# A change to a kernel

A Trainium2 kernel in raw Bass. Each change is traced through the code before it is run; then its result is given, and at the end why.

## The inputs

From the reference program:

~~~python
D_MODEL = 1024
BATCH = 1
SEQ = 512
DEPTH = 1
N_MIXERS = 2
N_ATTN_LAYERS = (DEPTH + N_MIXERS - 1) // N_MIXERS
N_FOURIER_LAYERS = DEPTH // N_MIXERS
N_DIFF_HEADS = 8
DIFF_HEAD_DIM = D_MODEL // N_DIFF_HEADS // 2
DIFF_V_DIM = 2 * DIFF_HEAD_DIM
Q_BLOCK = 128
N_FOURIER_GROUPS = 4
FOURIER_GROUP_DIM = D_MODEL // N_FOURIER_GROUPS
N_EXPERT_GROUPS = 4
EXPERTS_PER_GROUP = 4
N_EXPERTS = N_EXPERT_GROUPS * EXPERTS_PER_GROUP
EXPERT_TOP_K = 2
D_EXPERT = D_MODEL // 2
N_ADA = 6
ADA_INIT_SCALE = 0.5
EPS = 1e-6
DEPTH_2 = 2
N_ATTN_HEADS = 8
HEAD_DIM = D_MODEL // 16
ATTN_DIM = N_ATTN_HEADS * HEAD_DIM
FORGET_BIAS_MEAN = 3.0
POOL_WINDOWS = (2, 4, 8, 16)
N_POOL_GROUPS = len(POOL_WINDOWS)
POOL_GROUP_DIM = D_MODEL // 8
POOL_DIM = N_POOL_GROUPS * POOL_GROUP_DIM
EVEN_IN_DIM = 3 * ATTN_DIM + N_ATTN_HEADS + POOL_DIM
EVEN_MIX_DIM = ATTN_DIM + POOL_DIM
CONV_DIM = D_MODEL
CONV_WIDTH = 31
D_FF = 2816
FFN_CONV_WIDTH = 3
N_EVEN = (DEPTH_2 + 1) // 2
def setup_inputs(seed=0):
    out = dict(first_inputs(seed))
    for name, value in second_inputs(seed + 1).items():
        if name != "x":
            out[name + "_2"] = value
    return out
def setup_inputs(seed=0):
    import zlib
    import numpy as np
    out = dict(_drawn_inputs(seed))
    spreads = {}
    factors = {'norm_mix': 5.969,
     'norm_ffn': 4.306,
     'attn_lam_q1': 200.0,
     'attn_lam_k1': 53.16,
     'attn_lam_q2': 8.0,
     'attn_lam_k2': 8.0,
     'attn_subln': 6.316,
     'router_group_b': 8.0,
     'router_expert_b': 8.0,
     'even_q_norm_g_2': 6.118,
     'even_k_norm_g_2': 4.964,
     'odd_dw_b_2': 3.254,
     'odd_ln_b_2': 6.627,
     'ffn_conv_b_2': 3.172}
    for name, (base, spread) in spreads.items():
        noise = np.random.default_rng([zlib.crc32(name.encode()), seed]).standard_normal(out[name].shape)
        drawn = base * np.exp(spread * noise) if base else spread * noise
        out[name] = __import__('jax').numpy.asarray(drawn.astype(out[name].dtype))
    for name, factor in factors.items():
        out[name] = (out[name] * factor).astype(out[name].dtype)
    return out
~~~

## The kernel

This version passes the check below. Parts that the changes do not touch are left out, as marked.

~~~python
from contextlib import ExitStack
import concourse.bass as bass
from concourse import mybir
F32 = mybir.dt.float32
F32R = mybir.dt.float32r
I32 = mybir.dt.int32
U32 = mybir.dt.uint32
ALU = mybir.AluOpType
ACT = mybir.ActivationFunctionType
AX = mybir.AxisListType
P = 128
T = 512
NT = T // P
D = 1024
KC = D // P
H = 8
# ... lines 17 to 22 left out
FC = FF // P
WIN = (2, 4, 8, 16)
TAPS = 31
SLOTS = 4
AHEAD = 2
RING = 12
# ... lines 29 to 31 left out
PHASE = 56
MEAN = 6
EPS = 1e-6
BIG = 1e30
LAST_FIRST = [KC - 1, KC - 2] + list(range(KC - 2))
# ... lines 37 to 45 stand in the diff
SPREAD_AFTER = {15: 4, 16: 5, 18: 6, 19: 7}
OUT_BANKS = (3, 5, 1, 7, 3, 5, 1, 7)
OUT_EARLY = {22: ((0, 4), (1, 4)), 23: ((0, 5), (1, 5)), 24: ((0, 0), (1, 0), (2, 4)), 25: ((0, 1), (1, 1), (2, 5)),
             26: ((2, 0), (2, 1), (0, 6), (1, 6)), 27: ((2, 6), (0, 2), (1, 2), (2, 2)),
             28: ((3, 4), (3, 5), (3, 0), (3, 1)), 29: ((0, 7), (1, 7), (2, 7), (3, 6)), 30: ((3, 2), (3, 7))}
class Cols:
    def __init__(self, widths):
        self.at, self.n = {}, 0
        for name, w in widths:
            self.at[name] = (self.n, w)
            self.n += w
    def __getitem__(self, name):
        a, w = self.at[name]
# ... lines 59 to 67 left out
class Stream:
    def __init__(self, sem, name, src, raw, hi, lo, loaded=None, before=0):
        self.src, self.raw, self.hi, self.lo = src, raw, hi, lo
        self.loaded = [sem(f"{name}_loaded{s}") for s in range(SLOTS)] if loaded is None else loaded
        self.before = before
        self.hi_done = sem(f"{name}_hi_done")
        self.lo_done = sem(f"{name}_lo_done")
        self.used = sem(f"{name}_used")
    def load(self, sp, i, c, src_i=None):
        s = c % SLOTS
        j = i if src_i is None else src_i
        src = self.src[j:j + 1, s] if isinstance(j, int) else self.src[bass.ds(j, 1), s]
        sp.wait_ge(self.lo_done, i * SLOTS + (c + 1))
        sp.dma_start(self.raw[:, s, :], src).then_inc(self.loaded[s], 16)
    def split_hi(self, act, i, c):
        s = c % SLOTS
        act.wait_ge(self.loaded[s], i * 16 + (self.before + 16 * (c // SLOTS + 1)))
        act.wait_ge(self.used, i * SLOTS + (c + 1))
        act.activation(self.hi[:, s, :], self.raw[:, s, :], ACT.Copy).then_inc(self.hi_done, 1)
    def split_lo(self, dve, i, c):
        s = c % SLOTS
        dve.wait_ge(self.hi_done, i * SLOTS + (c + 1))
        dve.tensor_tensor(self.lo[:, s, :], self.raw[:, s, :], self.hi[:, s, :].bitcast(F32),
                          ALU.subtract).then_inc(self.lo_done, 1)
# ... lines 92 to 98 left out
class ExpertStream:
    def __init__(self, sem, src, ring, hi, lo, loaded):
        self.src, self.ring, self.hi, self.lo = src, ring, hi, lo
        self.loaded = loaded
        self.hi_done = sem("m_hi_done")
        self.lo_done = sem("m_lo_done")
        self.used = sem("m_used")
    def load(self, sp, base, i, c):
        sp.wait_ge(self.lo_done, base + (c + 1))
        src = self.src[i:i + 1, c] if isinstance(i, int) else self.src[bass.ds(i, 1), c]
        sp.dma_start(self.ring[:, c], src).then_inc(self.loaded[c][0], 16)
    def split_hi(self, act, base, lap, c):
        loaded, before = self.loaded[c % RING]
        act.wait_ge(loaded, lap * 16 + (before + 16 * (c // RING + 1)))
        act.wait_ge(self.used, base + (c + 1))
        act.activation(self.hi[c % PARTS_M], self.ring[:, c % RING], ACT.Copy).then_inc(self.hi_done, 1)
    def split_lo(self, dve, base, c):
        dve.wait_ge(self.hi_done, base + (c + 1))
        dve.tensor_tensor(self.lo[c % PARTS_M], self.ring[:, c % RING], self.hi[c % PARTS_M].bitcast(F32),
                          ALU.subtract).then_inc(self.lo_done, 1)
# ... lines 119 to 124 left out
def build(nc, a, out):
    ctx = ExitStack()
    with ctx:
        def sb(name, shape, dt=F32, stack=ctx):
            return stack.enter_context(nc.sbuf_tensor(name, shape, dt))
        def sem(name):
            return ctx.enter_context(nc.semaphore(name))
# ... lines 132 to 183 left out
        with ExitStack() as st:
# ... lines 185 to 198 left out
            r_kept = const[:, CONST["before"].start:CONST["before"].start + T]
            sel = const[:, CONST["before"].start:CONST["dist"].stop].rearrange("p (h c) -> p h c", h=H)
            pt2 = sb("pt2", [P, 2, NT, P], stack=st)
            fl = sb("fl", [P, 5, NT * H], stack=st)
            cq, fix16 = o_std, o_r.rearrange("p t h -> p (t h)").rearrange("p (n c) -> p n c", n=2)
            gain_q = o_ssq[:, 0, 0:1]
        with ExitStack() as st:
            gv_hi = sb("gv_hi", [P, FC, T], F32R, stack=st)
            gv_lo = sb("gv_lo", [P, FC, T], F32R, stack=st)
# ... lines 208 to 222 stand in the diff
                pos_of = sb("pos_of", [P, 2, NT, NE], stack=st2)
                first_of = sb("first_of", [P, NT, P], F32R, stack=st2)
                pos_first = sb("pos_first", [P, P], stack=st2)[:, 0:NT]
                sb("h_tok_at", [P, KC * T - 2 * NT * NE * (FIELDS + 1) - T - P], stack=st2)
                h_tok = sb("h_tok", [P, NT, D], stack=st2)
            y_tok = sb("y_tok", [P, 2, NT, D], stack=st)
            e_x0 = sb("e_x0", [P, D], stack=st)
# ... lines 230 to 266 left out
        ps = ctx.enter_context(nc.psum_tensor("ps", [P, 8, T], F32))
        SSQ, RB = 7, 6
# ... lines 269 to 287 left out
        def C(name, i=0, w=None):
            s = CONST[name]
            return const[:, s] if w is None else const[:, s.start + i:s.start + i + w]
        def PR(name, i=0, w=None):
            s = PARAM[name]
            return param[:, s] if w is None else param[:, s.start + i:s.start + i + w]
        def PR_at(name, i, per=1, off=0):
            s = PARAM[name]
            at = i * per + (s.start + off)
            return param[:, at:at + 1] if isinstance(i, int) else param[:, bass.ds(at, 1)]
        sa = Stream(sem, "a", a["w_a"], raw, w_hi, w_lo)
        def sems(names):
            return [sem(n) for n in names.split()]
        in_const, in_x, in_x1, in_param, in_c = sems("in_const in_x in_x1 in_param in_c")
        in_ada = [sem(f"in_ada{f}") for f in range(KC)]
        in_late = [sem(f"in_late{s}") for s in range(SLOTS)]
        sb_ = Stream(sem, "b", a["w_b"], raw, w_hi, w_lo, in_late, 16 * KC)
        fetched = [sem(f"fetched{s}") for s in range(2)]
        sm = ExpertStream(sem, a["w_m"], ring, [w_hi[:, s] for s in range(SLOTS)] + [m_hi[:, s] for s in range(PARTS_M - SLOTS)],
# ... lines 307 to 309 left out
        ones_done, cond_done = sems("ones_done cond_done")
        ada_step, mod_done, rb_copied = sems("ada_step mod_done rb_copied")
        late_done = sem("late_done")
        x_new, sq_done, sq_free = sems("x_new sq_done sq_free")
        std_done, rstd_done, rms_step, rb_done = sems("std_done rstd_done rms_step rb_done")
        t_done, hhi_done, hlo_done = sems("t_done hhi_done hlo_done")
        acc_free, v_mm, v_out = sems("acc_free v_mm v_out")
        lam_step, lam_mm, lam_e = sems("lam_step lam_mm lam_e")
        hd_ready, s_ready, s_free, nm_ready, exp_ready = sems("hd_ready s_ready s_free nm_ready exp_ready")
        r_ready, c_ready, a_ready = sems("r_ready c_ready a_ready")
        tr_ready, pt_ready, o_ready, o_copied, o_squared = sems("tr_ready pt_ready o_ready o_copied o_squared")
        o_std_done, o_r_done, o_scaled, o_tr = sems("o_std_done o_r_done o_scaled o_tr")
        h_turned, h_tok_done, shift_done, h_stored, router_mm = sems("h_turned h_tok_done shift_done h_stored router_mm")
        wr_step, bias_mm, gain_diag_done, shift_in, std_split = sems("wr_step bias_mm gain_diag_done shift_in std_split")
        route, route_sel, route_exp, rounds_done = sems("route route_sel route_exp rounds_done")
        onehot_done, slots_done, slot_idx, iota_done, idx_ready = sems("onehot_done slots_done slot_idx iota_done idx_ready")
        first_turned, first_hi, first_lo = lam_mm, bias_mm, wr_step
        e_turned, e_hi_done, e_lo_done = sems("e_turned e_hi_done e_lo_done")
        silu_done, hid_done, hid_turned, hid_hi_done, hid_lo_done = sems(
            "silu_done hid_done hid_turned hid_hi_done hid_lo_done")
        y_evicted, scattered, y_free, y_added, y_turned = sems("y_evicted scattered y_free y_added y_turned")
        y_loaded = in_ada
        out_sem = sem("out_sem")
        w2_in, b_sq, b_ms, b_ln, b_rt, qk_new = sems("w2_in b_sq b_ms b_ln b_rt qk_new")
        v2_done, zeroed, u2_done = sems("v2_done zeroed u2_done")
        wf_hi_done, f_mm, f_copied = lam_e, v_mm, cond_done
        wf_done = sem("wf_done")
        f_step, f_exp = sems("f_step f_exp")
        negc_done, glu_zero = ones_done, rb_copied
        sel_done = sem("sel_done")
        c_stored, c_spread = in_c, y_loaded
        win_step, mix_step, mixed_done, pool_mm = sems("win_step mix_step mixed_done pool_mm")
        g_ck, g_nck, g_s, g_free, g_nm, g_exp, g_r, g_p = sems(
            "g_ck g_nck g_s g_free g_nm g_exp g_r g_p")
        g_tr, g_pt, g_o, g_hi, g_lo = sems("g_tr g_pt g_o g_hi g_lo")
# ... lines 345 to 351 stand in the diff
        @block.sync
        def _(sp):
            sp.dma_start(cond[:], a["c"]).then_inc(in_c, 16)
            sp.dma_start(x[:, 0:KC // 2], a["x"][0]).then_inc(in_x, 16)
# ... lines 356 to 358 left out
            for f in range(KC):
                sp.dma_start(ada[:, f], a["ada_a"][f]).then_inc(in_ada[f], 16)
                if f < SLOTS:
                    sa.load(sp, 0, f)
# ... lines 363 to 383 left out
            sp.dma_start(shift_read[:], s_dram.broadcast_to([P, D])).then_inc(shift_in, 16)
# ... lines 385 to 415 left out
            sp.dma_start(w_pool[:], a["w_pool"]).then_inc(w2_in, 16)
            sp.dma_start(w_f[:], a["w_f"]).then_inc(w2_in, 16)
            def spread_neg_c(h):
                if h >= 4:
                    sp.wait_ge(g_free, 2 * NT * (h // 2 - 1))
                sp.dma_start(nck[:, h % 4], c_dram[h:h + 1].broadcast_to([P, T])).then_inc(c_spread[h % 4], 16)
            for c in range(SLOTS, 5 * SLOTS):
                sb_.load(sp, c // SLOTS, c % SLOTS)
                if c == Q2 + 4 + SLOTS:
                    sp.wait_ge(negc_done, 1 + 1)
                    sp.dma_start(c_dram, negc[0:H]).then_inc(c_stored, 16)
                    sp.wait_ge(c_stored, 16 + 16)
                    for h in range(1, 4):
# ... lines 429 to 435 stand in the diff
                sp.wait_ge(x_new, 6 * KC + n + 1)
                sp.dma_start(out[:, m], x[:, m]).then_inc(out_sem, 16)
            sp.wait_ge(out_sem, 16 * KC)
        @block.scalar
        def _(act):
            norm = [0]
            def rms_square(n, j, k, ready=None, src=x, sem=x_new):
                if j == 0:
                    sqrt_table()
                if ready is not None:
                    act.wait_ge(sem, ready + j + 1)
                act.wait_ge(sq_free, KC * n + j + 1)
                act.activation(tmp[:, j % 4], src[:, k], ACT.Square).then_inc(sq_done, 1)
            def squares_of_both(ready):
                for j, k in enumerate(LAST_FIRST):
                    act.wait_ge(x_new, ready + j + 1)
                    act.wait_ge(sq_free, KC * 2 + max(4, 2 * j - 2))
                    act.activation(tmp[:, j % 4], x[:, k], ACT.Square).then_inc(sq_done, 1)
            def sqrt_table():
                act.activation(scrap[:, 0:1], ones[:, 0:1], ACT.Sqrt)
            def rms_squares(n, ready=None, src=x, order=range(KC), sem=x_new):
                for j, k in enumerate(order):
                    rms_square(n, j, k, ready, src, sem)
            def gained_hi(k, f, ready):
                act.wait_ge(x_new, ready + k + 1)
                act.activation(h_hi[:, k], x[:, k], ACT.Copy, scale=PR("ffn_norm", f * KC + k, 1)).then_inc(hhi_done, 1)
# ... lines 462 to 471 left out
            def rms_std(n):
                act.wait_ge(sq_free, 4 + KC * (n + 1))
                act.activation(std, ps[:, sum_bank(n), 0:P], ACT.Sqrt, bias=C("eps"), scale=1.0 / D).then_inc(std_done, 1)
            def hi_parts(at, bias=None, after={}):
                for k in range(KC):
                    act.wait_ge(t_done, at + k + 1)
                    if bias is None:
                        ins = act.activation(h_hi[:, k], tmp[:, k % 4], ACT.Copy)
                    else:
                        ins = act.activation(h_hi[:, k], tmp[:, k % 4], ACT.Identity, bias=bias(k))
                    ins.then_inc(hhi_done, 1)
# ... lines 483 to 490 left out
            for k in range(KC):
# ... lines 492 to 494 left out
                act.activation(tmp[:, k % 4], x[:, k], ACT.Square).then_inc(sq_done, 1)
# ... lines 496 to 498 left out
            for k in range(KC):
                act.wait_ge(t_done, k + 1)
                act.activation(h_hi[:, k], tmp[:, k % 4], ACT.Identity, bias=mod[:, k:k + 1]).then_inc(hhi_done, 1)
                sa.split_hi(act, 0, k + 1)
            def stage_bias(h):
                if h >= 2:
                    act.wait_ge(s_free, NT * (h - 1))
                act.activation(hd_bias[:, h % 2], C("dist"), ACT.Copy, scale=C("slope", h, 1)).then_inc(hd_ready, 1)
# ... lines 507 to 512 left out
            for b in range(2 * NT):
# ... lines 514 to 518 left out
                act.activation(v[:, t, n * T:(n + 1) * T], ps[:, b], ACT.Copy).then_inc(v_out, 1)
# ... lines 520 to 525 left out
            def exps(g, half):
                act.wait_ge(nm_ready, g + 1)
                act.activation(at_p[:, g % 2 * 2 + half], at_p[:, g % 2 * 2 + half], ACT.Exp,
                               bias=at_nm[:, g % 2, half:half + 1],
# ... lines 530 to 547 left out
            def o_hi(h):
                act.wait_ge(o_tr, h + 1)
                act.activation(h_hi[:, h], ps[:, o_bank(h)], ACT.Copy, scale=subln[:, 0:1]).then_inc(hhi_done, 1)
# ... lines 551 to 599 left out
            for t in range(NT):
                act.wait_ge(h_turned, t + 1)
                act.activation(h_tok[:, t].rearrange("p (b c) -> p b c", b=2), ps[:, turned_at(t):turned_at(t) + 2], ACT.Copy,
                               scale=r_tok[:, t:t + 1]).then_inc(h_tok_done, 1)
# ... lines 604 to 683 left out
            def ln_qk(i, key):
                act.wait_ge(b_ms, 2 * i + key + 1)
                bank = SSQ if i else 2 + key
                act.activation(sq2[:, key], ps[:, bank], ACT.Ln, bias=C("eps")).then_inc(b_ln, 1)
            def exp_qk(i, key):
                act.wait_ge(b_ln, 2 * i + key + 1)
                act.activation(sq2[:, key], sq2[:, key], ACT.Exp, scale=-0.5).then_inc(b_rt, 1)
            def evict_u(i):
                sb_.multiplied(act, 0, U2 + 3 * i)
                act.activation(u2[:, i, 16:], ps[:, 1], ACT.Copy).then_inc(u2_done, 1)
            def pooled_hi(g):
                act.wait_ge(pool_mm, g + 1)
                act.activation(a_hi[:, NG + g], ps[:, SSQ], ACT.Copy, scale=PR("pool_scale", g, 1)).then_inc(hhi_done, 1)
            def first_neg_c():
                act.wait_ge(g_ck, 1)
                act.activation(nck[:, 0], ps[:, 0], ACT.Copy).then_inc(g_nck, 1)
# ... lines 700 to 711 left out
            def g_out_hi(both):
                i, q = both // NT, both % NT
                act.wait_ge(g_o, both + 1)
                act.activation(a_hi[:, i, q * P:(q + 1) * P], ps[:, RB, 0:P], ACT.Copy).then_inc(g_hi, 1)
            act.wait_ge(f_step, 2)
            act.activation(fl[:, 2], fl[:, 1], ACT.Exp, scale=-1.0).then_inc(f_exp, 1)
# ... lines 718 to 732 left out
            for g in range(GSTEPS):
                i, t = g // 8, g % 8
                more = i + 1 < H // 2
# ... lines 736 to 767 left out
            def ffn_act(f, n, t_at, i0, c0):
                rms_std(n)
                sb_.split_hi(act, i0, c0 + AHEAD)
                def up(it, first):
                    for c in range(SLOTS):
# ... lines 773 to 777 left out
                        act.activation(tmp[:, c], ps[:, c], ACT.Identity,
                                       scale=PR_at("ffn_w", it, 6, 3 * p + (f * 2 + val) * 3 * FC + 2),
                                       bias=PR_at("ffn_b", it, 2, p + (f * 2 + val) * FC)).then_inc(tap0, 1)
                        if val:
# ... lines 782 to 784 left out
                            at = slice(p, p + 1) if first else bass.ds(it * 2 + p, 1)
                            act.activation(gv_hi[:, at], tmp[:, c:c + 1], ACT.Copy).then_inc(ghi_done, 1)
                up(0, True)
                with act.Fori(1, 2 * FC // SLOTS) as it:
                    up(it, False)
                last = FC if f == 0 else FC - AHEAD
                i1, c1 = i0 + 2 * FC // SLOTS, c0
                with act.Fori(0, FC // SLOTS) as it:
                    for c in range(SLOTS):
                        sb_.split_hi(act, it + i1, c1 + c + AHEAD)
                for c in range(FC // SLOTS * SLOTS, last):
                    sb_.split_hi(act, i1, c1 + c + AHEAD)
            ffn_act(0, 4, 3 * KC, 6, 0)
            rms_squares(5, ready=4 * KC, order=LAST_FIRST)
# ... lines 799 to 832 stand in the diff
            for k in range(KC):
                act.wait_ge(t_done, 5 * KC + k + 1)
                act.activation(act_out[:, k], tmp[:, k % 4], ACT.Silu, bias=PR("ln_b", k, 1)).then_inc(ln_silu, 1)
                act.wait_ge(ln_silu, k + 1)
                act.activation(c_hi[:, k], act_out[:, k], ACT.Copy).then_inc(hhi_done, 1)
# ... lines 838 to 840 left out
        def _(pe):
            def rms_sum(n, k, src=None):
                pe.wait_ge(sq_done, KC * n + k + 1)
                sum_of(tmp[:, k % 4] if src is None else src[:, k], 0, k == 0, k == KC - 1, bank=sum_bank(n))
            def sum_of(sq, at, first, end, by=None, bank=SSQ):
# ... lines 846 to 849 left out
            def spread(rows, bank):
                for t in range(NT):
                    last = pe.matmul(ps[:, bank, t * P:(t + 1) * P], C("pick", t * P, P), rows, start=True, stop=True,
                                     skip_group_check=True)
# ... lines 854 to 867 left out
            def parts_made(k, at):
                pe.wait_ge(hlo_done, at + k + 1)
# ... lines 870 to 983 left out
            pe.matmul(ps[:, RB, LAM_AT:LAM_AT + 2], ones[0:DH, :], lam_prod[0:DH, :], start=True, stop=True,
                      skip_group_check=True).then_inc(lam_mm, 1)
# ... lines 986 to 1075 left out
            def slots_of(made):
                pe.wait_ge(onehot_done, made)
                for b in range(2 * NT):
                    last = pe.matmul(ps[:, SSQ, 0:NE * FIELDS], onehot[:, b // NT, b % NT],
                                     tok_table[:, b].rearrange("p e f -> p (e f)"), start=(b == 0), stop=(b == 2 * NT - 1),
                                     skip_group_check=True)
# ... lines 1082 to 1119 left out
            def expert_down(base, c0, n):
                pe.wait_ge(hid_lo_done, n + 2)
                pe.wait_ge(y_evicted, n + 1)
                for f in range(FEC):
                    sm.ready(pe, base, c0 + f)
                    for half in range(2):
                        hi, lo = sm.parts(c0 + f, half, T)
                        dst = ps[:, 5 + half]
# ... lines 1128 to 1169 left out
            for t in range(NT):
                pe.wait_ge(y_added, t + 1)
                for k in LAST_FIRST:
                    ins = pe.transpose(ps[:, k, t * P:(t + 1) * P], y_tok[:, 0, t, k * P:(k + 1) * P], C("ident"))
# ... lines 1174 to 1242 left out
            def running_sum():
                pe.wait_ge(f_step, 4)
                first = True
                for t in range(NT):
                    for j in range(t + 1):
                        last = pe.matmul(ps[:, RB, (NT + t) * H:(NT + t + 1) * H], C("upto") if j == t else ones[:],
                                         fl[:, 4, j * H:(j + 1) * H], start=first, stop=(j == t), skip_group_check=True)
                        first = False
# ... lines 1251 to 1268 left out
            def g_scores(both):
# ... lines 1270 to 1280 left out
                for j in range(2):
                    pe.matmul(ps[:, 2 * j, q * P:(q + 1) * P], C("ident"), C("causal"), start=False, stop=True,
                              skip_group_check=True).then_inc(g_s, 1)
# ... lines 1284 to 1336 left out
            for g in range(GSTEPS):
                i, t = g // 8, g % 8
                more = i + 1 < H // 2
# ... lines 1340 to 1367 left out
            def project(i, c0, x_at, norm, h_at=0):
                two_products(i, c0, 4, lambda k: h_at, src=(c_hi, c_lo))
                for m in range(2, KC):
                    sb_.ready(pe, i, c0 + m)
                    pe.wait_ge(x_new, x_at + m - 1)
# ... lines 1373 to 1376 left out
            def ffn_pe(f, n, h_at, i0, c0):
# ... lines 1378 to 1391 left out
                pe.wait_ge(x_new, (3 if f == 0 else 5) * KC + KC - 1)
# ... lines 1393 to 1411 left out
                def down(i, c, k, first, last_k):
                    sb_.ready(pe, i, c)
                    for m in LAST_FIRST:
                        last = product(ps[:, m], sb_.parts(c, m), None, first, last_k, gv_hi[:, k], gv_lo[:, k])
# ... lines 1416 to 1420 left out
                with pe.Fori(1, FC // SLOTS) as it:
                    for c in range(SLOTS):
                        down(it + i1, c0 + c, bass.ds(it * SLOTS + c, 1), False, False)
                for c in range(FC // SLOTS * SLOTS, FC):
                    down(i1, c0 + c, c, False, c == FC - 1)
            ffn_pe(0, 4, 3 * KC + NG, 6, 0)
# ... lines 1427 to 1444 stand in the diff
                for c in range(2 if first else 0, SLOTS):
                    sb_.ready(pe, it + 22, 2 + c)
                    pe.wait_ge(glu_done, it * 2 + (c // 2 + 1))
# ... lines 1448 to 1464 stand in the diff
            ffn_pe(1, 8, 6 * KC + NG, 28, 2)
        @block.vector
        def _(dve):
            def rms_spread(n, mean=False):
                if mean:
                    dve.wait_ge(sq_free, 4 + KC * (n + 1))
                    dve.tensor_scalar(rstd, ps[:, SSQ, 0:P], 1.0 / D, None, ALU.mult).then_inc(rstd_done, 1)
                else:
                    dve.wait_ge(std_done, n + 1 - (n > MEAN))
                    dve.reciprocal(rstd, std).then_inc(rstd_done, 1)
            def normalise(h_at, gain, bias=None, after={}):
                def chunk(k):
                    dve.scalar_tensor_tensor(out=tmp[:, k % 4], in0=x[:, k], scalar=gain(k), in1=ps[:, RB],
                                             op0=ALU.mult, op1=ALU.mult).then_inc(t_done, 1)
                def lo(k):
                    dve.wait_ge(hhi_done, h_at + k + 1)
                    if bias is None:
                        ins = dve.tensor_tensor(h_lo[:, k], tmp[:, k % 4], h_hi[:, k].bitcast(F32), ALU.subtract)
                    else:
                        ins = dve.scalar_tensor_tensor(out=h_lo[:, k], in0=tmp[:, k % 4], scalar=bias(k),
                                                       in1=h_hi[:, k].bitcast(F32), op0=ALU.add, op1=ALU.subtract)
                    ins.then_inc(hlo_done, 1)
# ... lines 1487 to 1500 left out
            dve.tensor_scalar(subln[:], PR("subln"), 1.0 - LAM_INIT, None, ALU.mult).then_inc(lam_step, 1)
# ... lines 1502 to 1509 left out
            for k in range(KC):
# ... lines 1511 to 1514 left out
                dve.scalar_tensor_tensor(out=scale1[:, k:k + 1], in0=mod[:, KC + k:KC + k + 1], scalar=1.0,
                                         in1=PR("norm_mix", k, 1), op0=ALU.add, op1=ALU.mult).then_inc(mod_done, 1)
                if k == 0:
                    dve.wait_ge(rb_done, 1)
                    dve.tensor_copy(rb_kept[:], ps[:, RB]).then_inc(rb_copied, 1)
# ... lines 1520 to 1825 left out
            dve.tensor_copy(sel[0:H, 0], const[0:H, CONST["ident"].start:CONST["ident"].start + 1].broadcast_to([H, P]))\
# ... lines 1827 to 1891 left out
            def g_out_lo(both):
                i, cols = both // NT, slice(both % NT * P, (both % NT + 1) * P)
                dve.wait_ge(g_hi, both + 1)
                dve.tensor_tensor(a_lo[:, i, cols], ps[:, RB, 0:P], a_hi[:, i, cols].bitcast(F32), ALU.subtract).then_inc(g_lo, 1)
# ... lines 1896 to 1900 left out
            for g in range(GSTEPS):
                i, t = g // 8, g % 8
                more = i + 1 < H // 2
# ... lines 1904 to 1929 left out
            for m in range(KC):
                sb_.multiplied(dve, 0, OUT2 + m)
                dve.tensor_tensor(x[:, m], ps[:, OUT_BANKS[m]], x[:, m], ALU.add).then_inc(x_new, 1)
# ... lines 1933 to 1935 left out
            def add_projected(i, c0, done=0):
                for m in range(KC):
# ... lines 1938 to 1940 left out
                    dve.tensor_tensor(x[:, m], ps[:, 4 + m % 2], x[:, m], ALU.add).then_inc(x_new, 1)
                    gained_lo(m, 1, 6 * KC + NG)
            def ffn_dve(f, n, h_at, i0, c0):
# ... lines 1944 to 1947 left out
                dve.tensor_copy(r_kept, ps[:, RB]).then_inc(r_kept_done, 1)
                dve.wait_ge(r_kept_done, f + 1)
                def lo_part(it, p):
                    dve.wait_ge(ghi_done, it * 2 + (f * FC + p + 1))
                    at = slice(p, p + 1) if isinstance(it, int) else bass.ds(it * 2 + p, 1)
# ... lines 1953 to 1984 left out
                for n, m in enumerate(LAST_FIRST):
# ... lines 1986 to 1989 left out
                    dve.tensor_tensor(x[:, m], ps[:, m], x[:, m], ALU.add).then_inc(x_new, 1)
# ... lines 1991 to 1993 left out
            dve.memset(glu[:, :, 0:TAPS - 1], 0.0).then_inc(glu_zero, 1)
            dve.wait_ge(glu_zero, 1 + 1)
            dve.sem_inc(glu_done, 2)
            rms_spread(5)
            sb_.split_lo(dve, 22, 2 + AHEAD)
            dve.wait_ge(rb_done, 6)
            normalise(4 * KC + NG, lambda k: PR("odd_norm", k, 1))
            def at(ap, q):
                return ap[:, q:q + 1] if isinstance(q, int) else ap[:, bass.ds(q, 1)]
# ... lines 2003 to 2069 stand in the diff
            for k in range(KC):
                dve.tensor_tensor(conv[:, k], conv[:, k], ps[:, RB], ALU.subtract).then_inc(centred, 1)
            rms_spread(7)
            sb_.split_lo(dve, 26, 2 + AHEAD)
            dve.wait_ge(rb_done, 8)
            for k in range(KC + 2):
                if k < KC:
                    if k >= 4:
                        dve.wait_ge(ln_silu, k - 3)
                    dve.scalar_tensor_tensor(out=tmp[:, k % 4], in0=conv[:, k], scalar=PR("ln_g", k, 1), in1=ps[:, RB],
# ... lines 2080 to 2087 left out
        def _(pool):
            def settle(slot):
                return pool.tensor_tensor(pool_carrier[:, slot:slot + 1], C("one"), C("one"), ALU.mult)
            pool.sem_inc(idx_ready, 1)
            pool.sem_inc(y_free, 2)
            pool.wait_ge(x_new, 1)
# ... lines 2094 to 2118 left out
            def scattered_to(r, e):
                pool.wait_ge(scattered, r * (16 * NE) + e * 16 + 16)
                settle(2).then_inc(y_free, 1)
            with pool.Fori(0, n_rounds) as r:
                pool.wait_ge(slot_idx, r * 3 + 3)
                done = r * (2 * NE - 1)
# ... lines 2125 to 2145 left out
            def window(g, d):
                n, w = g * (g + 1) // 2 + d, 2 ** d
                src = u2[:, g] if d == 0 else win[:, g] if (g - d) % 2 else win_tmp[:]
                dst = win_tmp[:] if (g - d) % 2 else win[:, g]
# ... lines 2150 to 2154 left out
                pool.tensor_tensor(dst[:, 2 * w - 1:], src[:, 2 * w - 1:], src[:, w - 1:16 + T - w], ALU.add)\
                   .then_inc(win_step, 1)
            for g in range(NG):
                for d in range(g + 1):
                    window(g, d)
            pool.wait_ge(x_new, 5 * KC)
# ... lines 2161 to 2175 stand in the diff
def constants():
    import numpy as np
    p = np.arange(P)[:, None]
    c = np.arange(P)[None, :]
    f = np.zeros((P, CONST.n), np.float32)
    f[:, CONST["ident"]] = p == c
    f[:, CONST["before"]] = p < c
    f[:, CONST["upto"]] = p <= c
    f[:, CONST["dist"]] = np.abs(p - (np.arange(2 * T - P)[None, :] - (T - P)))
    f[:, CONST["causal"]] = np.where(c <= p, 0.0, -BIG)
    f[:, CONST["iota"]] = c
    f[:, CONST["slope"]] = -2.0 ** (-8.0 * np.arange(1, H + 1) / H)
# ... lines 2188 to 2223 left out
def kernel(**inputs):
# ... lines 2225 to 2248 left out
    arrays = {
        "const": constants(),
        "param": par,
        "x": np.ascontiguousarray(g["x"][0].T.reshape(2, KC // 2, P, T).transpose(0, 2, 1, 3)),
        "c": np.ascontiguousarray(np.broadcast_to(g["c"].reshape(1, D), (P, D))),
        "ada_a": np.ascontiguousarray(ada[0:2].transpose(1, 2, 0, 3)),
        "ada_b4": np.ascontiguousarray(ada[2:6]).reshape(4 * KC, P, D),
        "w_a": np.concatenate([by_rows(w_in[:, 2 * D:], D),
                               by_heads(w_in[:, :D], w_in[:, D:2 * D]), by_columns(g["attn_w_out"][0])])
                 .reshape(-1, SLOTS, P, 1024),
        "w_r": np.concatenate([g["router_group_w"][0], g["router_expert_w"][0].reshape(D, NE)], 1)
                 .reshape(KC, P, NG + NE).transpose(1, 0, 2).copy(),
# ... lines 2261 to 2266 stand in the diff
    aps = {k: nc.dram_tensor(f"in_{k}", v.shape, mybir.dt.from_np(v.dtype), kind="ExternalInput").ap()
           for k, v in arrays.items()}
    out = nc.dram_tensor("out", (P, KC, T), F32, kind="ExternalOutput").ap()
    build(nc, aps, out)
    r = run(nc, [{f"in_{k}": v for k, v in arrays.items()}], core_ids=[0])
    y = r.results[0]["out"]
    return y.transpose(1, 0, 2).reshape(D, T).T.reshape(1, T, D)
~~~

## The check

Each version is built for the chip and then run in the instruction-level simulator with its race detector on. The run must end, and the outputs must be finite and agree with the reference within bounds. A version can fail by a data race, a semaphore race, a deadlock, NaN or inf, wrong values, a read of memory that it has not written, or a refusal by the build. The simulator fills memory that was never written with NaN and refuses most reads of bytes that still belong to an earlier tile. The race detector takes semaphore waits and drains, with what follows from them, as order. Queue order serves between TensorE's matmuls and transposes, except in the row-tile case below; on another engine it does not order a compute instruction's write after an earlier compute instruction's read, whatever the distance. It also counts as data races, when nothing orders them, two engines on one PSUM bank and 32-partition quadrant, reads included; two matmuls from different row tiles of one tiling mode into one bank and quadrant; and two Pool instructions in which different Q7 cores both read or both write the same 16 partitions, the cores being counted from each operand's start partition. A wait on an engine's compute instruction covers its earlier compute instructions. Most reads of SBUF or PSUM bytes last written under another tensor's name are refused, padding included.

## Change 1, to the kernel above

~~~diff
--- before.py
+++ after.py
@@ -37,9 +37,17 @@
 A_GROUPS = 32 // SLOTS
 STREAM_B = 180
 POOL_TAPS = 9
-PE_TAPS = 6
-DVE_TAPS = TAPS - POOL_TAPS - PE_TAPS
-LAST_MORE = 10
+SHIFTS = 4
+GROUPS = P // 32
+PE_SETS = 3
+NEXT_SETS = 5
+LAST_SETS = 6
+DVE_TAPS = TAPS - POOL_TAPS - SHIFTS * PE_SETS
+LAST_TAPS = TAPS - SHIFTS * LAST_SETS
+SPLIT_AT = (4, 6)
+LO_AT = (4, 7)
+ON_FRESH = (3, 5, 7, 9)
+CONV_I = 24
 LAM_INIT = 0.2
 Q2, K2, U2, OUT2 = 4, 5, 6, 16
 GSTEPS = NT * H
@@ -208,15 +216,16 @@
         with ExitStack() as st:
             with ExitStack() as st2:
                 act_out = sb("act_out", [P, KC, T], stack=st2)
-            diag_last = act_out[:, 0:4].rearrange("p a (b c) -> p (a b) c", c=P)
+            blocks = act_out[:].rearrange("p k (n c) -> p (k n) c", c=32)
             c_lo = sb("c_lo", [P, KC, T], F32R, stack=st)
             c_hi = sb("c_hi", [P, KC, T], F32R, stack=st)
             conv = sb("conv", [P, KC, T], stack=st)
             prod = sb("prod", [P, 4, T], stack=st)
             sig = sb("sig", [P, 2, T], stack=st)
             part = sb("part", [P, 2, T], stack=st)
-            diag = sb("diag", [P, 2, PE_TAPS, P], stack=st)
+            shifted = sb("shifted", [P, 2, GROUPS, SHIFTS * (LAST_SETS - 1) + T], stack=st)
             glu = sb("glu", [P, 2, TAPS - 1 + T], stack=st)
+            taps_w = sb("taps_w", [P, 32 + GROUPS * (PE_SETS * (KC - 2) + NEXT_SETS + LAST_SETS)], stack=st)
         with ExitStack() as st:
             with ExitStack() as st2:
                 tok_table = sb("tok_table", [P, 2 * NT, NE, FIELDS], F32R, stack=st2)
@@ -345,7 +354,9 @@
         tap0, tap1, conv_done, silu2, gv_done, ghi_done, glo_done, down_done = sems(
             "tap0 tap1 conv_done silu2 gv_done ghi_done glo_done down_done")
         z_done, r_kept_done = sems("z_done r_kept_done")
-        diag_done, diag_more, pe_taps, merged = sems("diag_done diag_more pe_taps merged")
+        pe_taps = sem("pe_taps")
+        taps_in, blocks_done = w2_in, sel_done
+        shifted_in = [sem(f"shifted_in{p}") for p in range(2)]
         sig_done, glu_done, dve_tap, prod_done, part_step, part_done, centred, ln_silu = sems(
             "sig_done glu_done dve_tap prod_done part_step part_done centred ln_silu")
         block = ctx.enter_context(nc.Block())
@@ -429,7 +440,31 @@
                         spread_neg_c(h)
                 if c in SPREAD_AFTER:
                     spread_neg_c(SPREAD_AFTER[c])
-            with sp.Fori(5, STREAM_B // SLOTS) as i:
+            with sp.Fori(5, CONV_I) as i:
+                for c in range(SLOTS):
+                    sb_.load(sp, i, c)
+            sp.wait_ge(x_new, 5 * KC)
+            sp.dma_start(taps_w[:], a["taps_w"]).then_inc(taps_in, 16)
+            def shift_rows_of(q, p, first, sets):
+                n = SHIFTS * (sets - 1) + T
+                sp.wait_ge(glu_done, q + 3)
+                for g in range(GROUPS):
+                    rows = glu[32 * g:32 * (g + 1), p, first:first + n]
+                    src = bass.AP(rows.tensor, rows.offset, [rows.ap[0], [1, SHIFTS], rows.ap[1]])
+                    sp.dma_start(shifted[:, p, g, 0:n], src).then_inc(shifted_in[p], 16)
+            def conv_loads(i, at, last):
+                for c in range(SLOTS):
+                    sb_.load(sp, i, c)
+                    if c % 2:
+                        p = c // 2
+                        sets = (NEXT_SETS, LAST_SETS)[p] if last else PE_SETS
+                        shift_rows_of(at * 2 + p, p, 0 if last and p else POOL_TAPS, sets)
+            with sp.Fori(0, KC // 2 - 1) as at:
+                i = at + CONV_I
+                sp.lower_val(i)
+                conv_loads(i, at, False)
+            conv_loads(CONV_I + KC // 2 - 1, KC // 2 - 1, True)
+            with sp.Fori(CONV_I + KC // 2, STREAM_B // SLOTS) as i:
                 for c in range(SLOTS):
                     sb_.load(sp, i, c)
             for n, m in enumerate(LAST_FIRST):
@@ -799,34 +834,31 @@
             rms_std(5)
             sb_.split_hi(act, 22, 2 + AHEAD)
             hi_parts(4 * KC)
-            def conv_act(it, first):
+            def conv_act(it, first, last=False):
                 for c in range(SLOTS):
-                    if c or not first:
-                        sb_.split_hi(act, it + 22, 2 + c + AHEAD)
+                    if first and c == 1:
+                        sb_.split_hi(act, 22, 2 + c + AHEAD)
                     if c % 2:
                         p = c // 2
                         sb_.multiplied(act, it + 22, 2 + c)
                         act.wait_ge(glu_done, it * 2 + (p + 1))
                         act.activation(sig[:, p], ps[:, c], ACT.Sigmoid).then_inc(sig_done, 1)
-                        act.wait_ge(pe_taps, it * 2 + (p + 1))
-                        for j in range(PE_TAPS):
-                            act.activation(diag[:, p, j], C("ident"), ACT.Copy,
-                                           scale=PR_at("dw_w", it, 2 * TAPS, p * TAPS + POOL_TAPS + j))\
-                               .then_inc(diag_done, 1)
+                        if last and p:
+                            continue
                         act.wait_ge(glu_done, it * 2 + (2 + p + 1))
-                        act.activation(part[:, p], glu[:, p, 0:T], ACT.Copy,
+                        act.activation(part[:, p], glu[:, p, 0:T], ACT.Identity, bias=PR_at("dw_b", it, 2, p),
                                        scale=PR_at("dw_w", it, 2 * TAPS, p * TAPS)).then_inc(prod_done, 1)
                         for j in range(1, POOL_TAPS):
+                            if j in SPLIT_AT:
+                                sb_.split_hi(act, it + 22, 2 + c + 3 + SPLIT_AT.index(j))
                             n = p * (POOL_TAPS - 1) + j - 1
                             act.wait_ge(part_step, it * (2 * POOL_TAPS - 2) + (n + 1))
                             act.activation(prod[:, n % 4], glu[:, p, j:j + T], ACT.Copy,
                                            scale=PR_at("dw_w", it, 2 * TAPS, p * TAPS + j)).then_inc(prod_done, 1)
-            for j in range(LAST_MORE):
-                act.activation(diag_last[:, j], C("ident"), ACT.Copy,
-                               scale=PR("dw_w", (KC - 1) * TAPS + POOL_TAPS + PE_TAPS + j, 1)).then_inc(diag_more, 1)
             conv_act(0, True)
-            with act.Fori(1, KC // 2) as it:
+            with act.Fori(1, KC // 2 - 1) as it:
                 conv_act(it, False)
+            conv_act(KC // 2 - 1, False, True)
             rms_squares(7, ready=0, src=conv, sem=centred)
             rms_std(7)
             sb_.split_hi(act, 26, 2 + AHEAD)
@@ -1427,18 +1459,19 @@
             pe.wait_ge(x_new, 4 * KC + 2)
             rms_sums(5)
             pe.wait_ge(x_new, 5 * KC)
-            def taps(q, p):
-                pe.wait_ge(glu_done, q + 3)
-                pe.wait_ge(diag_done, (q + 1) * PE_TAPS)
+            def taps(it, p, last=False):
+                q = it * 2 + p
+                sets = (NEXT_SETS, LAST_SETS)[p] if last else PE_SETS
+                at = GROUPS * (PE_SETS * min(q, KC - 2) + (NEXT_SETS if q == KC - 1 else 0))
+                pe.wait_ge(shifted_in[p], it * (16 * GROUPS) + 16 * GROUPS)
                 pe.wait_ge(sq_done, q + (MEAN * KC - 1))
-                more = LAST_MORE if isinstance(q, int) and q == KC - 1 else 0
-                if more:
-                    pe.wait_ge(diag_more, more)
-                for j in range(PE_TAPS + more):
-                    by = diag[:, p, j] if j < PE_TAPS else diag_last[:, j - PE_TAPS]
-                    last = pe.matmul(ps[:, 4 + p], by, glu[:, p, POOL_TAPS + j:POOL_TAPS + j + T],
-                                     start=(j == 0), stop=(j == PE_TAPS + more - 1), skip_group_check=True)
-                last.then_inc(pe_taps, 1)
+                pe.wait_ge(blocks_done, 1 + (2 if last else 1))
+                for n in range(sets):
+                    for g in range(GROUPS):
+                        done = pe.matmul(ps[32 * g:32 * (g + 1), 4 + p], blocks[:, at + (g * sets + n)],
+                                         shifted[:, p, g, SHIFTS * n:SHIFTS * n + T], start=(n == 0), stop=(n == sets - 1),
+                                         skip_group_check=True, tile_position=(0, 32 * g))
+                done.then_inc(pe_taps, 1)
             def chunk_pair(it, first):
                 if first:
                     two_products(22, 2, 0, lambda k: 4 * KC + NG)
@@ -1448,17 +1481,17 @@
                     for k in range(KC):
                         last = product(ps[:, c], sb_.parts(2 + c, k), k, k == 0, k == KC - 1)
                     last.then_inc(sb_.used, 1)
-                    if c == 0 and not first:
-                        taps(it * 2 - 1, 1)
-                    if c == 2:
-                        taps(it * 2, 0)
+                    if c == 1:
+                        taps(it - 1, 1)
+                    if c == 3:
+                        taps(it, 0, it == KC // 2 - 1)
             pe.sem_inc(pe_taps, 2)
             chunk_pair(0, True)
-            with pe.Fori(1, KC // 2) as it:
+            for it in range(1, KC // 2):
                 chunk_pair(it, False)
-            taps(KC - 1, 1)
             for k in range(KC - 2):
                 rms_sum(MEAN, k, conv)
+            taps(KC // 2 - 1, 1, True)
             rms_sums(MEAN, src=conv, first=KC - 2)
             rms_sums(7)
             project(26, 2, 5 * KC, 8, 5 * KC + NG)
@@ -2003,67 +2036,78 @@
             def taps_dve(it, p):
                 q = it * 2 + p
                 own, fresh = ps[:, 4 + p:5 + p], ps[:, RB:RB + 1]
+                before = {}
+                dve.wait_ge(pe_taps, q + 3)
                 for n in range(DVE_TAPS):
-                    j = POOL_TAPS + PE_TAPS + n
-                    src = glu[:, p:p + 1, j:j + T]
-                    w = PR_at("dw_w", it, 2 * TAPS, p * TAPS + j)
-                    if n >= 2:
-                        dve.wait_ge(dve_tap, q * DVE_TAPS + (n - 1))
-                    if n == 0:
-                        ins = dve.tensor_scalar(fresh, src, w, PR_at("dw_b", it, 2, p), ALU.mult, ALU.add)
-                    else:
-                        if n == 1:
-                            dve.wait_ge(pe_taps, q + 3)
-                        acc = own if n % 2 else fresh
-                        dst = at(conv, q) if n == (DVE_TAPS - 1) // 2 * 2 else acc
-                        ins = dve.scalar_tensor_tensor(out=dst, in0=src, scalar=w, in1=acc, op0=ALU.mult, op1=ALU.add)
-                    ins.then_inc(dve_tap, 1)
+                    j = TAPS - DVE_TAPS + n
+                    on = n in ON_FRESH
+                    if on in before:
+                        dve.wait_ge(dve_tap, q * DVE_TAPS + (before[on] + 1))
+                    elif on:
+                        dve.wait_ge(part_done, q + 3)
+                    acc = fresh if on else own
+                    src = part[:, p:p + 1] if on and on not in before else acc
+                    if n in LO_AT:
+                        sb_.split_lo(dve, it + 22, 2 + p * 2 + 6 + LO_AT.index(n))
+                    dve.scalar_tensor_tensor(out=at(conv, q) if n == ON_FRESH[-1] else acc, in0=glu[:, p:p + 1, j:j + T], scalar=PR_at("dw_w", it, 2 * TAPS, p * TAPS + j),
+                                             in1=src, op0=ALU.mult, op1=ALU.add).then_inc(dve_tap, 1)
+                    before[on] = n
+                dve.wait_ge(dve_tap, (q + 1) * DVE_TAPS)
+                dve.tensor_tensor(at(conv, q), at(conv, q), own, ALU.add).then_inc(sq_done, 1)
+            def next_taps():
+                q, p = KC - 2, 0
                 dve.wait_ge(part_done, q + 3)
-                dve.wait_ge(dve_tap, (q + 1) * DVE_TAPS)
-                dve.tensor_tensor(own, own, part[:, p:p + 1], ALU.add).then_inc(merged, 1)
-                dve.wait_ge(merged, q + 1)
-                dve.tensor_tensor(at(conv, q), at(conv, q), own, ALU.add).then_inc(sq_done, 1)
+                dve.scalar_tensor_tensor(out=conv[:, q], in0=glu[:, p, TAPS - 2:TAPS - 2 + T], scalar=PR("dw_w", q * TAPS + TAPS - 2, 1),
+                                         in1=part[:, p], op0=ALU.mult, op1=ALU.add).then_inc(dve_tap, 1)
+                dve.wait_ge(pe_taps, q + 3)
+                dve.scalar_tensor_tensor(out=ps[:, 4], in0=glu[:, p, TAPS - 1:TAPS - 1 + T], scalar=PR("dw_w", q * TAPS + TAPS - 1, 1),
+                                         in1=ps[:, 4], op0=ALU.mult, op1=ALU.add).then_inc(dve_tap, 1)
+                dve.wait_ge(dve_tap, q * DVE_TAPS + 2)
+                dve.tensor_tensor(conv[:, q], conv[:, q], ps[:, 4], ALU.add).then_inc(sq_done, 1)
             def last_taps():
-                q, p, own, fresh = KC - 1, 1, ps[:, 5], (ps[:, RB], ps[:, 0])
-                count = DVE_TAPS - LAST_MORE
-                for n in range(count):
-                    j = TAPS - count + n
+                q, p, before = KC - 1, 1, (KC - 2) * DVE_TAPS + 2
+                fresh = ps[:, RB], ps[:, 4]
+                dve.wait_ge(sq_done, MEAN * KC + KC - 1)
+                for n in range(LAST_TAPS):
+                    j = TAPS - LAST_TAPS + n
                     src, w, acc = glu[:, p, j:j + T], PR("dw_w", q * TAPS + j, 1), fresh[n % 2]
                     if n >= 2:
-                        dve.wait_ge(dve_tap, q * DVE_TAPS + (n - 1))
-                        ins = dve.scalar_tensor_tensor(out=conv[:, q] if n == count - 2 else acc, in0=src, scalar=w, in1=acc,
+                        dve.wait_ge(dve_tap, before + n - 1)
+                        ins = dve.scalar_tensor_tensor(out=conv[:, q] if n == LAST_TAPS - 1 else acc, in0=src, scalar=w, in1=acc,
                                                        op0=ALU.mult, op1=ALU.add)
                     elif n:
                         ins = dve.tensor_scalar(acc, src, w, None, ALU.mult)
                     else:
                         ins = dve.tensor_scalar(acc, src, w, PR("dw_b", q, 1), ALU.mult, ALU.add)
                     ins.then_inc(dve_tap, 1)
-                dve.wait_ge(dve_tap, q * DVE_TAPS + count)
+                dve.wait_ge(dve_tap, before + LAST_TAPS)
                 dve.tensor_tensor(conv[:, q], conv[:, q], fresh[1], ALU.add).then_inc(dve_tap, 1)
-                dve.wait_ge(part_done, q + 3)
-                dve.wait_ge(dve_tap, q * DVE_TAPS + count + 1)
-                dve.tensor_tensor(conv[:, q], conv[:, q], part[:, p], ALU.add).then_inc(merged, 1)
+                dve.wait_ge(dve_tap, before + LAST_TAPS + 1)
                 dve.wait_ge(pe_taps, q + 3)
-                dve.wait_ge(merged, q + 1)
-                dve.tensor_tensor(conv[:, q], conv[:, q], own, ALU.add).then_inc(sq_done, 1)
-            def conv_pair(it, first):
+                dve.tensor_tensor(conv[:, q], conv[:, q], ps[:, 5], ALU.add).then_inc(sq_done, 1)
+            def conv_pair(it, first, last=False):
                 for c in range(SLOTS):
-                    if c or not first:
-                        sb_.split_lo(dve, it + 22, 2 + c + AHEAD)
+                    if first and c == 1:
+                        sb_.split_lo(dve, 22, 2 + c + AHEAD)
                     if c % 2:
                         p = c // 2
                         q = it * 2 + p
                         dve.wait_ge(sig_done, q + 1)
                         dve.wait_ge(part_done, q + 1)
-                        dve.wait_ge(pe_taps, q + 1)
                         dve.tensor_tensor(glu[:, p, TAPS - 1:], ps[:, c - 1], sig[:, p], ALU.mult).then_inc(glu_done, 1)
-                        if p:
+                        if first and p == 0:
+                            for n in range(2):
+                                sb_.split_lo(dve, 22, 2 + 4 + n)
+                        if last and p:
+                            next_taps()
+                        elif p:
                             taps_dve(it, 0)
                         elif not first:
                             taps_dve(it - 1, 1)
             conv_pair(0, True)
-            with dve.Fori(1, KC // 2) as it:
+            with dve.Fori(1, KC // 2 - 1) as it:
                 conv_pair(it, False)
+            conv_pair(KC // 2 - 1, False, True)
             last_taps()
             rms_spread(MEAN, mean=True)
             dve.wait_ge(rb_done, MEAN + 1)
@@ -2161,15 +2205,33 @@
             settle(0)
             pool.sem_inc(part_done, 2)
             pool.sem_inc(part_step, 4)
-            with pool.Fori(0, KC // 2) as it:
+            pool.wait_ge(taps_in, 32 + 16)
+            settle(2)
+            n = GROUPS * PE_SETS * (KC - 1)
+            for at, many in ((0, n), (n, GROUPS * LAST_SETS)):
+                shape = [P, many, 32]
+                pool.tensor_tensor(blocks[:, at:at + many], taps_w[:, 0:32].unsqueeze(1).broadcast_to(shape),
+                                   taps_w[:, 32 + at:32 + at + many].unsqueeze(2).broadcast_to(shape), ALU.mult).then_inc(blocks_done, 1)
+            def summed(it, p):
+                for j in range(1, POOL_TAPS):
+                    n = p * (POOL_TAPS - 1) + j - 1
+                    pool.wait_ge(prod_done, it * (2 * POOL_TAPS) + (p * POOL_TAPS + j + 1))
+                    pool.wait_ge(part_step, it * (2 * POOL_TAPS - 2) + (n + 4))
+                    pool.tensor_tensor(part[:, p], prod[:, n % 4], part[:, p], ALU.add).then_inc(part_step, 1)
+                pool.wait_ge(part_step, it * (2 * POOL_TAPS - 2) + (p * (POOL_TAPS - 1) + (POOL_TAPS - 1) + 4))
+                settle(p).then_inc(part_done, 1)
+            with pool.Fori(0, KC // 2 - 1) as it:
                 for p in range(2):
-                    for j in range(1, POOL_TAPS):
-                        n = p * (POOL_TAPS - 1) + j - 1
-                        pool.wait_ge(prod_done, it * (2 * POOL_TAPS) + (p * POOL_TAPS + j + 1))
-                        pool.wait_ge(part_step, it * (2 * POOL_TAPS - 2) + (n + 4))
-                        pool.tensor_tensor(part[:, p], prod[:, n % 4], part[:, p], ALU.add).then_inc(part_step, 1)
-                    pool.wait_ge(part_step, it * (2 * POOL_TAPS - 2) + (p * (POOL_TAPS - 1) + (POOL_TAPS - 1) + 4))
-                    settle(p).then_inc(part_done, 1)
+                    summed(it, p)
+            summed(KC // 2 - 1, 0)
+def tap_blocks(w):
+    import numpy as np
+    p, c = np.arange(P)[:, None], np.arange(32)[None, :]
+    w = w.reshape(TAPS, KC, GROUPS, 32)
+    def of(q, first, sets):
+        return w[first:first + SHIFTS * sets, q].reshape(sets, SHIFTS, GROUPS, 32).transpose(3, 1, 2, 0).reshape(P, -1)
+    return np.concatenate([(p // SHIFTS == c).astype(np.float32)] + [of(q, POOL_TAPS, PE_SETS) for q in range(KC - 2)]
+                          + [of(KC - 2, POOL_TAPS, NEXT_SETS), of(KC - 1, 0, LAST_SETS)], 1)
 def columns(v):
     import numpy as np
     return np.ascontiguousarray(np.reshape(v, (-1, P)).T)
@@ -2261,6 +2323,7 @@
         "w_m": expert_blocks(g["expert_w_gate"][0], g["expert_w_up"][0], g["expert_w_down"][0]),
         "w_pool": np.ascontiguousarray(g["even_w_pool_2"][0].transpose(1, 0, 2)),
         "w_f": np.ascontiguousarray(g["even_w_in_2"][0][:, 3 * T:3 * T + H].reshape(KC, P, H).transpose(1, 0, 2)),
+        "taps_w": tap_blocks(g["odd_dw_w_2"][0].reshape(TAPS, D)),
         "w_b": stream_b(g),
     }
     nc = bacc.Bacc("TRN2", target_bir_lowering=False, num_devices=1)
~~~

### Trace

1. Hunks in order.
- Constants: `SHIFTS`=4, `GROUPS`=4, `PE_SETS`=3, `NEXT_SETS`=5, `LAST_SETS`=6, so `DVE_TAPS`=31-9-12=10 and `LAST_TAPS`=31-24=7.
- SBUF: `diag_last` and `diag` go; `blocks` is a view of `act_out`; `shifted` and `taps_w` are new.
- Semaphores: `taps_in` aliases `w2_in`, `blocks_done` aliases `sel_done`, `shifted_in[p]` is new, the diag ones go.
- SP: loads are cut at i=24 and 28, with the `taps_w` load and the shifted copies of `glu` between.
- ACT: the diag builds go, and `split_hi` moves between taps.
- PE: `taps` uses four column tiles into banks 4 and 5.
- DVE: tap chains on banks 4/5, 6 and `part`; `split_lo` moves.
- Pool: builds `blocks`; q=7 has no partial sum.
- Host: `tap_blocks` and the input `taps_w`.

2. Space. The overlay holds `act_out`/`c_lo` 16384, `c_hi` 16384, `conv` 16384, `prod` 8192, `sig` 4096 and `part` 4096, which is 65536 bytes. `shifted` adds 2*4*532*4=17024, `glu` 4336 and `taps_w` 148*4=592, giving 87488. `gv_hi` plus `gv_lo`, printed just above, take 2*22*2048=90112. The new sum stays below that extent.

3. Does the shifted copy hold the right rows? The source AP is 32 partitions, then `[1, SHIFTS]`, then n elements. Dim 0 alone steps partitions, as the Trainium skill's DMA page requires, and only the source overlaps. Row 4r+s of group g holds `glu[32g+r, first+s+...]`. The largest column is 9+3+527=539 (q=6) or 3+531=534 (q=7), below 542. The moving slice `SHIFTS * n:SHIFTS * n + T` ends at 20+512=532, the width of `shifted`. In bounds.

4. Is tap coverage complete? For q=0..5: ACT/Pool 0..8, PE 9..20, DVE 21..30. For q=6: ACT/Pool 0..8, PE 9..28, DVE 29 and 30. For q=7: PE 0..23, DVE 24..30. Each tap occurs once. The bias is in `part` for q<7 and in `last_taps` for q=7.

5. Host layout. `of` transposes to (32, SHIFTS, GROUPS, sets), so row 4r+s and column g*sets+n hold w for tap first+4n+s. This matches `at + (g * sets + n)`. The column counts are 6*12=72 for q=0..5, 20 for q=6 and 24 for q=7, 116 in all. That agrees with the `taps_w` width: 32+4*(18+5+6)=148.

6. Streaming, for deadlock. Conv uses chunks 90..105. ACT has split through 91 (17*4+21+2), then 92 and 93. In it=0, p=0 `SPLIT_AT` gives 88+6=94 and 95; p=1 gives 96 and 97. In it=1 come 98, 99, 100, 101; it=3 ends at 106, 107. The next call is chunk 108 through `sb_.split_hi(act, 26, 2 + AHEAD)`.
DVE splits 94, 95 after the first `glu`, 96, 97 in `taps_dve(0, 0)`, and 98, 99 in `taps_dve(0, 1)`.
SP loads 96, 97 after low parts 92, 93, then waits `glu_done` 3. It loads 98, 99 after low parts 94, 95, which DVE makes right after that glu. PE reaches chunks 96, 97 after `taps(0, 0)` has released `taps_dve(0, 0)`. No cycle appears.

7. Reuse of `glu` and `shifted`. The DVE wait on `pe_taps` before writing glu is gone. Glu q comes after `taps_dve` of q-2, which begins with `dve.wait_ge(pe_taps, q + 3)`. That matmul waited for all four DMAs by `pe.wait_ge(shifted_in[p], it * (16 * GROUPS) + 16 * GROUPS)`: 64, 128, 192, 256. Both the DMA reads of glu and the matmul reads of `shifted` are therefore over. ACT's reads are covered by `part_done`.

8. PSUM. The four matmuls write disjoint quadrants of one bank from row tile 0, so they are column tiles; each quadrant's first carries `start=(n == 0)`. Against DVE, `sq_done` is awaited at q+47, meaning q-2 is finished on that bank. `last_taps` enters bank 4 after `sq_done` 55, i.e. after q=6. `dve_tap` reaches 60 after q=5 and 62 after `next_taps`, which equals `before`. These close.

9. Who writes `blocks`, and how many? PE indices: `at = GROUPS * (PE_SETS * min(q, KC - 2) + ...)`. For q=0 at=0, blocks 0..11. For q=5 at=60, blocks 60..71. For q=6 at=72, 20 blocks, 72..91. For q=7 at=4*(18+5)=92, 24 blocks, 92..115.
Pool: `n = GROUPS * PE_SETS * (KC - 1)` is 4*3*7=84, and `for at, many in ((0, n), (n, GROUPS * LAST_SETS))` builds 0..83 and then 84..107. The union is 0..107. Blocks 108..115 are not built, though `taps_w` carries their weights. The second range begins 8 blocks too early because q=6 has five sets, not three.

10. Can something else write blocks 108..115? They are `act_out` elements 3456..3711, in k=6 and k=7. The only other printed write of `act_out` is the Silu, `act.activation(act_out[:, k], tmp[:, k % 4], ACT.Silu, ...)`, gated on `t_done` of the layer norm after all conv taps. `c_lo` shares the bytes but is another name, and its contents come from `act_out` later. At this overlay's start lies `gv_hi`, whose k=6 and 7 were written by ffn 0 under that name. The bytes are foreign when PE reads them.

11. Is the read reached? `taps(KC // 2 - 1, 1, True)` waits `blocks_done` at 3; with `sel_done` taken as 1 (its increment is left out), both Pool builds meet it. n=0 reads g=0 block 92, g=1 block 98, g=2 block 104, g=3 block 110. Block 110 is above 107. The fourth matmul of q=7 takes a stationary operand from bytes not written under `act_out`, on every schedule. q=6 reads 72..91, all built by the second increment.

12. Other places. `w2_in` goes from 32 to 48 only after `x_new` 40, late for the earlier loads. The Pool operands are SBUF float32 with broadcast inputs, and no PSUM is touched. Whether the builder accepts a [32,4,n] source against a [128,n] destination cannot be read off the lines; the element counts agree.

13. Forecast: the stated fault is certain and sits in index arithmetic. The version should stop at the read of `blocks[:, 110]` for q=7, bytes never written as `act_out` and last holding `gv_hi`. Were the read allowed, wrong values in channel chunk 7 would follow. No race, deadlock or build fault was found ahead of it.

Verdict before the run: it reads memory that it has not written, or goes out of bounds (chance of passing: 3 in 100).

### Result

The version read memory that it had not written, or went out of bounds.

~~~text
RuntimeError: Attempt to read data for sbuf tensor act_out (id: 69) accessed memory that's potentially conflicting with
  - gv_hi (line 137, 
~~~

## Trying a fix

Steps 9 to 11 found this fault: the refused read of `act_out`, whose bytes still conflict with `gv_hi`, fits `blocks[:, 110]`. The message is cut after line 137. The builds must cover all 116 blocks; splitting at 72 matches the `blocks_done` waits of `taps`.

~~~diff
--- before.py
+++ after.py
@@ -2208,6 +2208,6 @@
             pool.wait_ge(taps_in, 32 + 16)
             settle(2)
-            n = GROUPS * PE_SETS * (KC - 1)
-            for at, many in ((0, n), (n, GROUPS * LAST_SETS)):
+            n = GROUPS * PE_SETS * (KC - 2)
+            for at, many in ((0, n), (n, GROUPS * (NEXT_SETS + LAST_SETS))):
                 shape = [P, many, 32]
                 pool.tensor_tensor(blocks[:, at:at + many], taps_w[:, 0:32].unsqueeze(1).broadcast_to(shape),
~~~

The builds now cover blocks 0..71 and 72..115, exactly the 116 weight columns of `taps_w`. Chunks 0 to 5 need the first and wait for 2; chunks 6 and 7 need the second and wait for 3, so no count changes. `act_out` holds 128 such blocks, so space is unchanged. The remaining risk is a second fault in the final additions or the last pair, reached only after the refused read; their printed counts close. Chance of passing: 88 in 100.

The patched version passed the check.

The run confirms that the read is no longer refused and that the results agree; the patched version was not run on a chip. The patch cures the fault and gives up nothing. The forecast's "reached only after the refused read" is too wide: `taps(it, 0, it == KC // 2 - 1)`, half of the last pair, precedes that read in PE's queue. No other place needs mending.

## Why change 1 failed

The deciding rule is the check's: most reads of SBUF or PSUM bytes last written under another tensor's name are refused, this one among them, and a wait that is met says nothing of which bytes were written.

Before the change one constant, `LAST_MORE`, set the number of `diag_last` matrices that ACT wrote, the count that PE awaited on `diag_more`, and the number that PE read.

By the code a chip would be harmed too (not run): stale feed-forward values would serve as weights for all of group 3 and the last two sets of group 2 in chunk 7.

The trace in hindsight. The forecast was right. Step 9 decided it by setting the blocks that PE reads against those that Pool builds; steps 10 and 11 named the foreign tensor and the matmul that reads it. The recount agrees: 87488 bytes, 116 columns, 62 for `before`, and chunks 94 to 107 in the streaming.

Step 11 rests on `sel_done` standing at 1 beforehand, an increment that is left out. Steps 6 and 8 rest likewise on starting counts of `lo_done` and `sq_done` that are not printed; the patched version passes with all of these waits unchanged.

The doubt in step 12 about the [32,4,n] source is settled for the builder and the simulator: the failing version got as far as a read in the simulator, and the patched version keeps that copy and passes.

To carry over. When a table packs groups of unequal size and one engine builds it in ranges while another indexes it, list the last index built and the last index read for each group. A completion semaphore counts the build instructions, not the extent that they covered.
